# A change to a kernel

A Trainium2 kernel in Tile for eight cores. Each change is traced through the code before it is run; then its result is given, and at the end why.

## The inputs

From the reference program:

~~~python
D_MODEL = 1024
BATCH = 1
SEQ = 256
DEPTH = 1
GRID_W = 64
RET_HEADS = 4
RET_DK = 64
RET_DV = 64
NAT_HEADS = 4
NAT_DIM = 64
NAT_KH = 8
NAT_KW = 16
HGRN_HEADS = 4
HGRN_DK = 64
HGRN_DV = 64
DIFF_HEADS = 4
DIFF_DQK = 64
DIFF_DV = 128
N_BRANCH = 4
CHUNK = 64
Q_BLOCK = 128
N_EXPERTS = 64
TOP_K = 8
N_GROUPS = 8
TOPK_GROUPS = 4
EXPERT_HIDDEN = 256
SHARED_HIDDEN = 256
ROUTED_SCALE = 2.5
MOE_BLOCK = 128
EPS = 1e-5
MASK_VALUE = -1e30
ALPHA = (2.0 * DEPTH) ** 0.25
BETA = (8.0 * DEPTH) ** -0.25
RET_QK = RET_HEADS * RET_DK
RET_V = RET_HEADS * RET_DV
NAT_W = NAT_HEADS * NAT_DIM
HGRN_K = HGRN_HEADS * HGRN_DK
HGRN_V = HGRN_HEADS * HGRN_DV
DIFF_QK = DIFF_HEADS * 2 * DIFF_DQK
DIFF_V = DIFF_HEADS * DIFF_DV
SPLITS = (RET_QK, RET_QK, RET_V, RET_V,
          NAT_W, NAT_W, NAT_W,
          HGRN_K, HGRN_K, HGRN_K, HGRN_V, HGRN_V,
          DIFF_QK, DIFF_QK, DIFF_V)
IN_WIDTH = sum(SPLITS)
kernel_name = 'hybrid_gated_encoder_block'
def setup_float32(seed: int = 0) -> dict:
    key = jax.random.key(0)
    ks = iter(jax.random.split(key, 32))
    nrm = lambda shape, scale: scale * jax.random.normal(next(ks), shape, jnp.float32)
    L, D = DEPTH, D_MODEL
    return {
        'x': nrm((BATCH, SEQ, D), 1.0),
        'ln_in_g': 1.0 + nrm((D,), 0.02),
        'ln_in_b': nrm((D,), 0.02),
        'w_in': nrm((L, D, IN_WIDTH), D ** -0.5),
        'w_gate': nrm((L, D, N_BRANCH * D), D ** -0.5),
        'b_gate': nrm((L, N_BRANCH * D), 0.1),
        'w_br_ret': nrm((L, RET_V, D), RET_V ** -0.5),
        'w_br_nat': nrm((L, NAT_W, D), NAT_W ** -0.5),
        'w_br_hgrn': nrm((L, HGRN_V, D), HGRN_V ** -0.5),
        'w_br_diff': nrm((L, DIFF_V, D), DIFF_V ** -0.5),
        'w_out': nrm((L, D, D), BETA * D ** -0.5),
        'ret_gn': 1.0 + nrm((L, RET_HEADS, RET_DV), 0.02),
        'nat_rpb': nrm((L, NAT_HEADS, 2 * NAT_KH - 1, 2 * NAT_KW - 1), 0.1),
        'hgrn_lb': nrm((L, 2, HGRN_K), 1.0),
        'hgrn_gn': 1.0 + nrm((L, HGRN_HEADS, HGRN_DV), 0.02),
        'diff_lambda': nrm((L, 4, DIFF_DQK), 0.1),
        'diff_subln': 1.0 + nrm((L, DIFF_HEADS, DIFF_DV), 0.02),
        'ln1_g': 1.0 + nrm((L, D), 0.02),
        'ln1_b': nrm((L, D), 0.02),
        'w_router': nrm((L, D, N_EXPERTS), D ** -0.5),
        'router_bias': nrm((L, N_EXPERTS), 0.01),
        'w_e_gate': nrm((L, N_EXPERTS, D, EXPERT_HIDDEN), D ** -0.5),
        'w_e_up': nrm((L, N_EXPERTS, D, EXPERT_HIDDEN), D ** -0.5),
        'w_e_down': nrm((L, N_EXPERTS, EXPERT_HIDDEN, D), BETA * EXPERT_HIDDEN ** -0.5),
        'w_s_gate': nrm((L, D, SHARED_HIDDEN), D ** -0.5),
        'w_s_up': nrm((L, D, SHARED_HIDDEN), D ** -0.5),
        'w_s_down': nrm((L, SHARED_HIDDEN, D), BETA * SHARED_HIDDEN ** -0.5),
        'ln2_g': 1.0 + nrm((L, D), 0.02),
        'ln2_b': nrm((L, D), 0.02),
    }
def setup_float32(seed=0):
    import zlib
    import numpy as np
    out = dict(_drawn_inputs(seed))
    spreads = {}
    factors = {'ret_gn': 3.95,
     'nat_rpb': 3.574,
     'hgrn_gn': 4.619,
     'diff_subln': 3.894,
     'ln2_g': 3.112,
     'ln2_b': 2.739}
    for name, (base, spread) in spreads.items():
        noise = np.random.default_rng([zlib.crc32(name.encode()), seed]).standard_normal(out[name].shape)
        drawn = base * np.exp(spread * noise) if base else spread * noise
        out[name] = jnp.asarray(drawn.astype(out[name].dtype))
    for name, factor in factors.items():
        out[name] = (out[name] * factor).astype(out[name].dtype)
    return out
def setup_inputs():
    return {k: jnp.asarray(v).astype(jnp.bfloat16) for k, v in setup_float32(0).items()}
~~~

## The kernel

This version passes the check below. Parts that the changes do not touch are left out, as marked.

~~~python
import math
from contextlib import ExitStack
import concourse.bass as bass
from concourse import mybir
BF = mybir.dt.bfloat16
F32 = mybir.dt.float32
F16 = mybir.dt.float16
I32 = mybir.dt.int32
U16 = mybir.dt.uint16
AF = mybir.ActivationFunctionType
OP = mybir.AluOpType
AXX = mybir.AxisListType.X
G8 = [list(range(8))]
AX = ("core_a", "core_b", "hbm")
EPS = 1e-5
ALPHA = 2.0 ** 0.25
SL = 64
NB = 256 // SL - 1
NL = 6
SLOTS = [(0, 1024, 64), (256, 1280, 64), (2048, 3072, 128), (2304, 3136, 128), (768, 3584, 128),
         (2816, 3648, 128), (512, 1536, 64), (2560, 4096, 128), (1792, 4160, 128)]
def input_shard_spec():
    e = (None, AX, None, None)
    return {
        "w_e_gate": e, "w_e_up": e, "w_e_down": e,
        "w_br_ret": (None, None, AX), "w_br_nat": (None, None, AX),
        "w_br_hgrn": (None, None, AX), "w_br_diff": (None, None, AX),
        "w_out": (None, AX, None),
        "w_s_gate": (None, None, AX), "w_s_up": (None, None, AX), "w_s_down": (None, AX, None),
    }
def kernel(tc, ins, outs):
    with ExitStack() as st:
        _body(st, tc, ins, outs)
def _body(st, tc, ins, outs):
    nc = tc.nc
    V, A, PE, PL, SP = nc.vector, nc.scalar, nc.tensor, nc.gpsimd, nc.sync
    cp = st.enter_context(tc.sbuf_pool(name="cp", bufs=1))
    wk = st.enter_context(tc.sbuf_pool(name="wk", bufs=2))
    ps = st.enter_context(tc.psum_pool(name="ps", bufs=8))
    def T(shape, dt, name, tag=None):
        return cp.tile(shape, dt, name=name, tag=tag or name)
    def PS(name, dt=F32):
        return ps.tile([128, 512 if dt == F32 else 1024], dt, name=name, tag="ps")
# ... lines 44 to 49 left out
    warm = T([128, 256], F16, "warm")
    for i, v in enumerate((id16, idb)):
        PL.memset(v[:], 0.0)
        tc.keep_in_program_order(PL.affine_select(out=v[:], in_=v[:], pattern=[[1, 128]], compare_op=OP.not_equal, fill=1.0, base=0, channel_multiplier=-1))
# ... lines 54 to 59 left out
    A.dma_start(out=rows[0:8, :], in_=ins["ln_in_g"][:].rearrange("(k p) -> k p", p=128))
    A.dma_start(out=rows[8:16, :], in_=ins["ln_in_b"][:].rearrange("(k p) -> k p", p=128))
    xo = T([128, 256], BF, "xo")
    for t in range(2):
        A.dma_start(out=xo[t * 64:(t + 1) * 64, :], in_=ins["x"][0, bass.ds(pid * 16 + t * 128, 16), :].rearrange("pp (q j) -> q pp j", q=4))
# ... lines 65 to 69 left out
    def bulk(out, in_, depth=4):
        d = SP.dma_start(out=out, in_=in_)
        if len(chain) >= depth:
            tc.add_manual_dep(d.ins, chain[-depth].ins.name,
                              mybir.DependencyInfo(mybir.DependencyClass.Sync, mybir.DependencyReason.DATA),
                              reason="limit the transfers in flight")
        chain.append(d)
# ... lines 77 to 102 left out
    def load_expert(e):
        for hf in range(2):
            ks = slice(hf * 4, hf * 4 + 4)
            bulk(weg(e)[:, ks, :], ins["w_e_gate"][0, e].rearrange("(k p) n -> p k n", p=128)[:, ks, :])
            bulk(weu(e)[:, ks, :], ins["w_e_up"][0, e].rearrange("(k p) n -> p k n", p=128)[:, ks, :])
        for hf in range(2):
            bulk(wed(e)[:, hf, :], ins["w_e_down"][0, e].rearrange("(k p) n -> p k n", p=128)[:, hf, :])
# ... lines 110 to 114 left out
    V.memset(antf[:], 0.0)
    PL.affine_select(out=antf[:], in_=antf[:], pattern=[[1, 128]], compare_op=OP.not_equal, fill=1.0, base=-127, channel_multiplier=1)
    anti = T([128, 128], BF, "anti")
    V.memset(anti[:], 0.0)
    for hb in range(2):
        PL.affine_select(out=anti[:], in_=anti[:], pattern=[[1, 128]], compare_op=OP.not_equal, fill=1.0, base=-63 - 128 * hb, channel_multiplier=1)
    scr = wall[:, 5, :].bitcast(F32)
    dist = scr[:, 0:512].bitcast(I32)
    PL.iota(dist.rearrange("p (a b) -> p a b", a=2), [[-128, 2], [1, 256]], base=0, channel_multiplier=-1)
    jj = wk.tile([128, 64], I32, name="jj", bufs=1)
    ii = wk.tile([128, 64], I32, name="ii", bufs=1)
    PL.iota(jj[:], [[0, 64]], base=0, channel_multiplier=1)
    PL.iota(ii[:].rearrange("p (a b) -> p a b", a=2), [[0, 2], [1, 32]], base=0, channel_multiplier=0)
    cji = wk.tile([128, 64], I32, name="cji", bufs=1)
    PL.iota(cji[:], [[1, 64]], base=0, channel_multiplier=0)
    bsi = T([128, 129], I32, "bsi")
    PL.iota(bsi[:, 0:128].rearrange("p (a b c) -> p a b c", a=2, b=4), [[64, 2], [0, 4], [1, 16]], base=0, channel_multiplier=0)
    PL.iota(bsi[:, 128:129], [[0, 1]], base=0, channel_multiplier=1)
    one16 = T([128, 128], F16, "one16")
    V.memset(one16[:], 1.0)
    tri = T([128, 128], F16, "tri")
    PL.affine_select(out=tri[:], in_=one16[:], pattern=[[1, 128]], compare_op=OP.is_gt, fill=0.0, base=0, channel_multiplier=-1)
    ioi = T([128, NB + 1, SL], I32, "ioi")
    PL.iota(ioi[:].rearrange("p a s -> p (a s)"), [[1, (NB + 1) * SL]], base=-1000, channel_multiplier=0)
    PL.dma_start(out=rows[16:48, :], in_=ins["b_gate"][0].rearrange("(k p) -> k p", p=128))
    PL.dma_start(out=rows[48:52, :], in_=ins["diff_subln"][0])
    PL.dma_start(out=rows[52:56, 0:64], in_=ins["ret_gn"][0])
    PL.dma_start(out=rows[52:56, 64:128], in_=ins["hgrn_gn"][0])
    rpb = T([128, 2, 4, 64], BF, "rpb")
    for r in range(4):
# ... lines 145 to 147 left out
        src = _reap(src[:, a0:a0 + 64], [[1, 64], [31, 4], [1, 64]])
        PL.dma_start(out=rpb[64 * (r % 2):64 * (r % 2) + 64, r // 2, :, :], in_=src)
    lamb = T([128, 256], BF, "lamb")
    PL.dma_start(out=lamb[:], in_=ins["diff_lambda"][0].rearrange("a b -> (a b)").unsqueeze(0).to_broadcast([128, 256]))
    vecs = T([128, 6, 256], BF, "vecs")
    for i, n in enumerate(["ln_in_g", "ln_in_b", "ln1_g", "ln1_b", "ln2_g", "ln2_b"]):
        src = ins[n][:] if n.startswith("ln_in") else ins[n][0]
        for t in range(2):
            PL.dma_start(out=vecs[t * 64:(t + 1) * 64, i, :], in_=_reap(src, [[256, 4], [0, 16], [1, 256]]))
    rbb = T([128, 64], BF, "rbb")
    PL.dma_start(out=rbb[:], in_=ins["router_bias"][0:1, :].to_broadcast([128, 64]))
    def keep_warm(n):
        w = PS("w")
        for i in range(n):
            tc.keep_in_program_order(PE.matmul(w[:, 0:256], lhsT=warm[:, 0:128], rhs=warm[:], start=True, stop=True))
    st6 = T([128, 2, 2, 6], F32, "st6")
    mv = T([128, 2, 2], F32, "mv")
    lnv = T([128, 2], F32, "lnv")
    rstd = T([128, 2], F32, "rstd")
    xn = T([128, 2, 1024], F16, "xn", "rv")
    for t in range(2):
        for c in range(2):
            V.bn_stats(st6[:, t, c, :], x_sb[:, t, c * 512:(c + 1) * 512])
        V.bn_aggr(mv[:, t, :], st6[:, t, :, :].rearrange("p a b -> p (a b)"))
        A.activation(lnv[:, t:t + 1], mv[:, t, 1:2], AF.Ln, bias=epst[:])
        A.activation(rstd[:, t:t + 1], lnv[:, t:t + 1], AF.Exp, scale=-0.5)
        V.tensor_scalar(xn[:, t, :], x_sb[:, t, :], mv[:, t, 0:1], rstd[:, t:t + 1], op0=OP.subtract, op1=OP.mult)
    keep_warm(14)
    colp = PS("colp", BF)
    PE.transpose(colp[:, 0:16], rows[0:16, :], idb[0:16, 0:16])
    cols = T([128, 64], F32, "cols")
    V.tensor_copy(cols[:, 0:16], colp[:, 0:16])
    hT = T([128, 8, 256], F16, "hT", "hT")
    tps = [PS("tpv", F16), PS("tpa", F16), PS("tpw", F16)]
    where = {0: (0, 0), 1: (0, 1), 2: (0, 2), 3: (0, 3), 4: (2, 0), 5: (1, 0), 6: (1, 1), 7: (1, 2)}
    KO = (0, 5, 1, 2, 6, 3, 7, 4)
    for t in range(2):
        for k in KO:
            i, c = where[k]
            c0 = c * 256 + t * 128
            PE.transpose(tps[i][:, c0:c0 + 128], xn[:, t, k * 128:(k + 1) * 128], id16[:])
    for k in KO:
        i, c = where[k]
        i = tps[i][:, c * 256:c * 256 + 256]
        if k < 5:
            V.tensor_scalar(hT[:, k, :], i, cols[:, k:k + 1], cols[:, 8 + k:9 + k], op0=OP.mult, op1=OP.add)
        else:
            A.activation(hT[:, k, :], i, AF.Identity, bias=cols[:, 8 + k:9 + k], scale=cols[:, k:k + 1])
    ln8 = T([128, 1], F32, "ln8")
    V.memset(ln8[:], -math.log(8.0))
    hc4 = T([128, 4, 3], F32, "hc4")
# ... lines 199 to 204 left out
    hcol = T([128, 6], F32, "hcol")
    def head_cols():
        colp2 = PS("colp2", BF)
        PE.transpose(colp2[:, 0:64], rows[:], idb[0:64, 0:64])
        V.tensor_copy(cols[:, 16:64], colp2[:, 16:64])
        V.tensor_scalar(hcol[:, 0:1], cols[:, bass.ds(h + 48, 1)], 0.8, None, op0=OP.mult)
        V.tensor_copy(hcol[:, 1:2], cols[:, bass.ds(h + 52, 1)])
        for b in range(4):
            V.tensor_scalar(hcol[:, 2 + b:3 + b], cols[:, bass.ds(pid + (16 + b * 8), 1)], -1.0, None, op0=OP.mult)
    thr = T([128, NL - 1], F32, "thr")
    for lv in range(1, NL):
        V.memset(thr[:, lv - 1:lv], float(2 ** (lv - 1)))
    ybuf = T([128, 2, 256], F16, "ybuf")
    V.memset(ybuf[:], 0.0)
    onesq = T([128, 128], BF, "onesq")
    gate = T([128, 4, 256], F16, "gate")
    gps = [PS("gp0"), PS("gp1")]
    for g in gps:
        V.memset(g[:, 0:1], 0.0)
    def gate_mm(b, ks):
        for k in ks:
            tc.keep_in_program_order(PE.matmul(gps[b // 2][:, (b % 2) * 256:(b % 2 + 1) * 256], lhsT=wgt[:, k, b, :], rhs=hT[:, k, :],
                                               start=(k == 0), stop=(k == 7)))
    def gates(half):
        hb = slice(half * 2, half * 2 + 2)
        lg = scr[:, 2048:3072].rearrange("p (b n) -> p b n", b=4)
        for b in (half * 2, half * 2 + 1):
            A.activation(lg[:, b, :], gps[half][:, (b % 2) * 256:(b % 2 + 1) * 256], AF.Exp, bias=hcol[:, 2 + b:3 + b], scale=-1.0)
        A.activation(lg[:, hb, :], lg[:, hb, :], AF.Ln, bias=1.0)
        A.activation(gate[:, hb, :], lg[:, hb, :], AF.Exp, scale=-1.0)
    def rms_tail(oall, g_col, out, mult):
        osq = wk.tile([128, 256], BF, name="osq", bufs=1)
        A.activation(osq[:], oall, AF.Square)
        msp = PS("msp")
        PE.matmul(msp[:, 0:256], lhsT=onesq[:], rhs=osq[:], start=True, stop=True)
        rs = wk.tile([128, 256], F32, name="rs", bufs=1)
        if mult is not None:
            tt = wk.tile([128, 256], F32, name="tt", tag="sg2", bufs=1)
            V.scalar_tensor_tensor(tt[:], oall, g_col, mult, op0=OP.mult, op1=OP.mult)
        A.activation(rs[:], msp[:, 0:256], AF.Ln, bias=epst[:])
        A.activation(rs[:], rs[:], AF.Exp, scale=-0.5)
        if mult is None:
            V.scalar_tensor_tensor(out, oall, g_col, rs[:], op0=OP.mult, op1=OP.mult)
        else:
            V.tensor_tensor(out, tt[:], rs[:], op=OP.mult)
    def proj(out, s, n, rhs_of_k):
        for k in KO:
            PE.matmul(out, lhsT=wq[:, k, s:s + n, :].rearrange("p s n -> p (s n)"), rhs=rhs_of_k(k), start=(k == KO[0]), stop=(k == KO[-1]))
# ... lines 253 to 257 left out
    def own_norm(z, g, b, outs_, warm=0):
        s6 = wk.tile([128, 6], F32, name="s6")
        tc.keep_in_program_order(V.bn_stats(s6[:], z))
        m2 = wk.tile([128, 2], F32, name="m2")
        V.bn_aggr(m2[:], s6[:])
        V.scalar_tensor_tensor(m2[:, 1:2], m2[:, 0:1], m2[:, 0:1], m2[:, 1:2], op0=OP.mult, op1=OP.add)
        sp = PS("stp")
        PE.matmul(sp[:, 0:2], lhsT=bsel[:], rhs=m2[:], start=True, stop=True)
        keep_warm(warm)
        m3 = wk.tile([128, 2], F32, name="m3")
        V.tensor_copy(m3[:], sp[:, 0:2])
        rs1 = wk.tile([128, 1], F32, name="rs1")
        V.scalar_tensor_tensor(rs1[:], m3[:, 0:1], m3[:, 0:1], m3[:, 1:2], op0=OP.mult, op1=OP.subtract)
        zn = wk.tile([128, 256], F32, name="zn", tag="PQ6", bufs=1)
        A.activation(rs1[:], rs1[:], AF.Ln, bias=epst[:], scale=-1.0)
        V.scalar_tensor_tensor(zn[:], z, m3[:, 0:1], g, op0=OP.subtract, op1=OP.mult)
        A.activation(rs1[:], rs1[:], AF.Exp, scale=-0.5)
        for o in outs_:
            V.scalar_tensor_tensor(o, zn[:], rs1[:], b, op0=OP.mult, op1=OP.add)
    def split16(v, hl):
        V.tensor_copy(hl[0][:], v[:])
        V.tensor_tensor(hl[1][:], v[:], hl[0][:], op=OP.subtract)
    ah = T([128, 256], F32, "ah")
    ahl = [T([128, 256], F16, "ah_hi"), T([128, 256], F16, "ah_lo")]
    def own_in():
        own_norm(xo[:], vecs[:, 0, :], vecs[:, 1, :], [ah[:]], warm=12)
        V.tensor_scalar(ah[:], ah[:], ALPHA, None, op0=OP.mult)
        split16(ah, ahl)
    fwd = lambda k: hT[:, k, :]
    rev = lambda k: hT[:, k, ::-1]
    qk = T([64, 2, 256], F16, "qk")
    vt = T([128, 2, 192], F16, "vt")
    with tc.If(pid < 4) as arm:
        V.memset(onesq[:], 0.0)
        V.memset(onesq[0:64, 0:64], 1.0 / 64)
        V.memset(onesq[64:128, 64:128], 1.0 / 64)
        V.tensor_scalar(jj[:], jj[:], 31, None, op0=OP.bitwise_and)
        xr = wk.tile([128, 64], I32, name="xr", bufs=1)
        V.tensor_tensor(xr[:], ii[:], jj[:], op=OP.bitwise_xor)
        gt = wk.tile([128, 64], F32, name="gt", bufs=1)
        V.tensor_tensor(gt[:], ii[:], jj[:], op=OP.is_gt)
        xf = wk.tile([128, 64], F32, name="xf", bufs=1)
        V.tensor_copy(xf[:], xr[:])
        V.tensor_tensor(xf[:], xf[:], gt[:], op=OP.mult)
        lm = wk.tile([128, NL, 64], U16, name="lm", bufs=1)
        V.tensor_scalar(lm[:, 0, :], xr[:], 0.0, None, op0=OP.is_equal)
        V.tensor_tensor(lm[:, 1:NL, :], xf[:].unsqueeze(1).to_broadcast([128, NL - 1, 64]),
                        thr[:].unsqueeze(2).to_broadcast([128, NL - 1, 64]), op=OP.is_ge)
        dm = wall[:, 6, 4096:5120].bitcast(F32)
        dz = scr[:, 512:1024]
        V.tensor_scalar(dz, dist, hc[:, 1:2], None, op0=OP.mult)
        V.scalar_tensor_tensor(dm, dist, hc[:, 0:1], dz, op0=OP.mult, op1=OP.min)
        A.activation(dm, dm, AF.Exp, bias=ln8[:])
        V.tensor_scalar(dz, dist, 0.0, 0.125, op0=OP.is_equal, op1=OP.mult)
        V.tensor_tensor(dm, dm, dz, op=OP.add)
        fp = PS("fp")
        proj(fp[0:64, 0:256], 2, 1, fwd)
        proj(fp[64:128, 0:256], 3, 1, rev)
        proj(fp[0:64, 256:512], 8, 1, fwd)
        proj(fp[64:128, 256:512], 8, 1, rev)
        fe = wall[:, 6, 5120:6144].bitcast(F32)
        fh = (slice(0, 256), slice(256, 512))
        for c in fh:
            A.activation(fe[:, c], fp[:, c], AF.Exp, scale=-1.0)
        for c in fh:
            A.activation(fe[:, c], fe[:, c], AF.Ln, bias=1.0)
        for c in fh:
            A.activation(fe[:, c], fe[:, c], AF.Exp, scale=-1.0)
        uu = fe[:, 0:256]
        q0 = wk.tile([128, 256], F16, name="q0", bufs=1)
        PQ = [wk.tile([128, 2, 256], F16, name=f"PQ{i}", tag=f"PQ{i}", bufs=1) for i in range(8)]
        QL, PR = [p[:, 0, :] for p in PQ], [p[:, 1, :] for p in PQ]
        V.tensor_scalar(QL[0], uu, -1.0, 1.0, op0=OP.mult, op1=OP.add)
        V.tensor_tensor(q0[:], fp[:, 256:512], fe[:, 256:512], op=OP.mult)
        V.tensor_tensor(PR[0], q0[:], uu, op=OP.mult)
        rp = PS("rp")
        proj(rp[0:64, 0:256], 0, 1, fwd)
        proj(rp[0:64, 256:512], 1, 1, fwd)
        V.tensor_copy(qk[:].rearrange("p a b -> p (a b)"), rp[0:64, :])
        vp = PS("vp")
        for t in range(2):
            for k in range(8):
                PE.matmul(vp[:, t * 192:t * 192 + 128], lhsT=hT[:, k, t * 128:(t + 1) * 128],
                          rhs=wq[:, k, 6:8, :].rearrange("p s n -> p (s n)"), start=(k == 0), stop=(k == 7))
        A.copy(vt[:, :, 0:128], vp[:, 0:384].rearrange("p (a b) -> p a b", a=2)[:, :, 0:128])
        vr = PS("vr")
        for t in range(2):
            PE.matmul(vr[:, t * 64:t * 64 + 64], lhsT=antf[:], rhs=vt[:, 1 - t, 64:128], start=True, stop=True)
        A.copy(vt[:, :, 128:192], vr[:, 0:128].rearrange("p (a b) -> p a b", a=2))
        gp2 = PS("gp2")
        proj(gp2[:, 0:256], 4, 2, fwd)
        sg = wk.tile([128, 256], F32, name="sg", tag="sg", bufs=1)
        A.activation(sg[:], gp2[:, 0:256], AF.Exp, scale=-1.0)
        A.activation(sg[:], sg[:], AF.Ln, bias=1.0)
        A.activation(sg[:], sg[:], AF.Exp, scale=-1.0)
        V.tensor_tensor(sg[:], gp2[:, 0:256], sg[:], op=OP.mult)
        head_cols()
        S32 = [wk.tile([128, 2, 32], F16, name=f"S32{d}", bufs=1) for d in range(2)]
        S128 = [wk.tile([128, 2, 128], F16, name=f"S128{d}", bufs=1) for d in range(2)]
        SX = [wk.tile([128, 128], F16, name=f"SX{d}", bufs=1) for d in range(2)]
        for d in range(2):
            V.memset(S32[d][:], 0.0)
            V.memset(S128[d][:], 0.0)
        def small_level(lv, K, Q):
            for d in range(2):
                lp = PS(f"lp{d}")
                ln = slice(64 * d, 64 * d + 64)
                for t in range(2):
                    for b in range(4):
                        c0 = t * 128 + b * 32
                        PE.matmul(lp[32 * b:32 * b + 32, t * 32:(t + 1) * 32], lhsT=K[ln, c0:c0 + 32], rhs=Q[ln, c0:c0 + 32],
                                  start=True, stop=True, skip_group_check=True)
                V.copy_predicated(S32[d][:].rearrange("p a b -> p (a b)"), lm[:, lv, :], lp[:, 0:64])
        small_level(0, QL[0], q0[:])
        tot = uu
        for lv in range(8):
            B = 1 << lv
            K, Q = QL[lv], PR[lv]
            if lv < 5:
                small_level(lv + 1, K, Q)
            elif lv == 5:
                for d in range(2):
                    lp = PS(f"lp{d}")
                    ln = slice(64 * d, 64 * d + 64)
                    for t in range(2):
                        for m in range(2):
                            c0 = t * 128 + m * 64
                            PE.matmul(lp[64 * m:64 * m + 32, t * 32:(t + 1) * 32], lhsT=K[ln, c0:c0 + 32], rhs=Q[ln, c0 + 32:c0 + 64],
                                      start=True, stop=True, skip_group_check=True)
                    for m in range(2):
                        A.copy(S128[d][64 * m:64 * m + 32, :, 64 * m + 32:64 * m + 64],
                               lp[64 * m:64 * m + 32, 0:64].rearrange("p (t i) -> p t i", t=2))
            elif lv == 6:
                for d in range(2):
                    lp = PS(f"lp{d}")
                    ln = slice(64 * d, 64 * d + 64)
                    for t in range(2):
                        PE.matmul(lp[0:64, t * 64:(t + 1) * 64], lhsT=K[ln, t * 128:t * 128 + 64], rhs=Q[ln, t * 128 + 64:t * 128 + 128],
                                  start=True, stop=True, skip_group_check=True)
                    A.copy(S128[d][0:64, :, 64:128], lp[0:64, 0:128].rearrange("p (t i) -> p t i", t=2))
            else:
                for d in range(2):
                    lp = PS(f"lp{d}")
                    ln = slice(64 * d, 64 * d + 64)
                    PE.matmul(lp[:, 0:128], lhsT=K[ln, 0:128], rhs=Q[ln, 128:256], start=True, stop=True)
                    A.copy(SX[d][:], lp[:, 0:128])
            gate_mm(lv // 2, range(lv % 2 * 4, lv % 2 * 4 + 4))
            if lv == 7:
                break
            nb = 128 // B
            pq = lambda l, o, du: _reap(PQ[l][:, 0, o:256], [PQ[l][:].ap[0], [256 + du, 2], [2 * B, nb], [1, B]])
            tf = _reap(tot[:, 1:2], [tot.ap[0], [-1, 2], [2, nb], [0, B]])
            V.tensor_tensor(pq(lv + 1, 0, B), pq(lv, 0, B), tf, op=OP.mult)
            A.copy(pq(lv + 1, B, -B), pq(lv, B, -B))
            tv = tot.rearrange("p (n s) -> p n s", s=2)
            if lv < 6:
                nt = wk.tile([128, nb], F32, name=f"tot{lv}", bufs=1)
                V.tensor_tensor(nt[:], tv[:, :, 0], tv[:, :, 1], op=OP.mult)
                tot = nt[:]
            if lv == 4:
                for d in range(2):
                    for b in range(4):
                        (A.copy if d == 0 else V.tensor_copy)(S128[d][32 * b:32 * b + 32, :, 32 * b:32 * b + 32], S32[d][32 * b:32 * b + 32, :, :])
        op_ = PS("op_")
        for half in range(2):
            o = op_[64:128, half * 128:(half + 1) * 128]
            for d in range(2):
                t = half if d == 0 else 1 - half
                vs = slice(64 + 64 * d, 128 + 64 * d)
                step = 1 if d == 0 else -1
                PE.matmul(o, lhsT=vt[:, t, vs], rhs=S128[d][:, t, ::step], start=(d == 0), stop=(d == 1 and t == 0), skip_group_check=True)
                if t == 1:
                    PE.matmul(o, lhsT=vt[:, 0, vs], rhs=SX[d][:, ::step], start=False, stop=(d == 1), skip_group_check=True)
        sp_ = PS("sp_")
        for t in range(2):
            PE.matmul(sp_[:, t * 256:(t + 1) * 256], lhsT=qk[:, 1, t * 128:(t + 1) * 128], rhs=qk[:, 0, :], start=True, stop=True)
        s16 = wk.tile([128, 512], F16, name="s16", bufs=1)
        V.tensor_tensor(s16[:], sp_[:], dm, op=OP.mult)
        for t in range(2):
            PE.matmul(op_[0:64, 0:256], lhsT=vt[:, t, 0:64], rhs=s16[:, t * 256:(t + 1) * 256], start=(t == 0), stop=(t == 1))
        oall = op_[:, 0:256]
        rms_tail(oall, hcol[:, 1:2], ybuf[:, 0, :], sg[:])
    with arm.Else():
        V.memset(onesq[:], 1.0 / 128)
        db = wk.tile([128, 512], BF, name="db", tag="PQ5", bufs=1)
        dd = scr[:, 512:1024]
        V.tensor_scalar(dd, dist, hc[:, 2:3], None, op0=OP.mult)
        V.scalar_tensor_tensor(db[:], dd, -1.0, dd, op0=OP.mult, op1=OP.min)
        cpi = wk.tile([128, 1], I32, name="cpi", bufs=1)
        V.tensor_copy(cpi[:], jj[:, 0:1])
        V.tensor_scalar(cpi[:], cpi[:], 63, None, op0=OP.bitwise_and)
        cpf = wk.tile([128, 1], F32, name="cpf", bufs=1)
        V.tensor_copy(cpf[:], cpi[:])
        V.tensor_scalar(cpf[:], cpf[:], -1.0, 55.0, op0=OP.mult, op1=OP.add)
        V.tensor_scalar(cpf[:], cpf[:], 0.0, 48.0, op0=OP.max, op1=OP.min)
        cjf = wk.tile([128, 64], F32, name="cjf", bufs=1)
        V.tensor_copy(cjf[:], cji[:])
        V.tensor_scalar(cjf[:], cjf[:], cpf[:], None, op0=OP.subtract)
        c1 = wk.tile([128, 64], F32, name="c1", bufs=1)
        V.tensor_scalar(c1[:], cjf[:], 0.0, None, op0=OP.is_ge)
        cm = wk.tile([128, 64], U16, name="cm", bufs=1)
        V.scalar_tensor_tensor(cm[:], cjf[:], 16.0, c1[:], op0=OP.is_lt, op1=OP.mult)
        nb8 = wk.tile([128, 8, 64], BF, name="nb8", tag="PQ3", bufs=1)
        V.memset(nb8[:], -8e30)
        r8 = wk.tile([128, 8, 64], BF, name="r8", tag="PQ4", bufs=1)
        V.tensor_scalar(r8[:], rpb[:].rearrange("p a b c -> p (a b) c"), 8.0, None, op0=OP.mult)
        V.copy_predicated(nb8[:], cm[:].unsqueeze(1).to_broadcast([128, 8, 64]), r8[:])
        lp_ = wk.tile([128, 2, 64], F32, name="lp_", bufs=1)
        lv4 = lamb[:].rearrange("p (a b c) -> p a b c", a=2, b=2)
        V.tensor_tensor(lp_[:], lv4[:, :, 0, :], lv4[:, :, 1, :], op=OP.mult)
        ls = wk.tile([128, 2], F32, name="ls", bufs=1)
        V.tensor_reduce(ls[:], lp_[:], axis=AXX, op=OP.add)
        A.activation(ls[:], ls[:], AF.Exp)
        lam = wk.tile([128, 1], F32, name="lam", bufs=1)
        V.scalar_tensor_tensor(lam[:], ls[:, 0:1], 0.2, ls[:, 1:2], op0=OP.add, op1=OP.subtract)
        qp = PS("qp")
        proj(qp[:, 0:256], 2, 2, fwd)
        proj(qp[:, 256:512], 4, 2, fwd)
        dqk = wk.tile([128, 2, 256], F16, name="dqk", bufs=1)
        V.tensor_copy(dqk[:].rearrange("p a b -> p (a b)"), qp[:])
        rp = PS("rp")
        proj(rp[0:64, 0:256], 0, 1, fwd)
        proj(rp[0:64, 256:512], 1, 1, fwd)
        A.copy(qk[:].rearrange("p a b -> p (a b)"), rp[0:64, :])
        sc = [PS(f"sc{m}") for m in range(3)]
        for m in range(3):
            for t in range(2):
                o = sc[m][:, t * 256:(t + 1) * 256]
                i0 = t * 128
                if m == 2:
                    PE.matmul(o, lhsT=qk[:, 0, i0:i0 + 128], rhs=qk[:, 1, :], start=True, stop=False)
                    PE.matmul(o, lhsT=anti[:], rhs=nb8[:, t * 4:t * 4 + 4, :].rearrange("p a b -> p (a b)"), start=False, stop=True)
                else:
                    ln = slice(64 * m, 64 * m + 64)
                    PE.matmul(o, lhsT=dqk[ln, 0, i0:i0 + 128], rhs=dqk[ln, 1, :], start=True, stop=False)
                    PE.matmul(o, lhsT=idb[:], rhs=db[:, t * 256:(t + 1) * 256], start=False, stop=True)
        vp = PS("vp")
        for t in range(2):
            for k in range(8):
                PE.matmul(vp[:, t * 192:t * 192 + 192], lhsT=hT[:, k, t * 128:(t + 1) * 128],
                          rhs=wq[:, k, 6:9, :].rearrange("p s n -> p (s n)"), start=(k == 0), stop=(k == 7))
        A.copy(vt[:].rearrange("p a b -> p (a b)"), vp[:, 0:384])
        for b in range(3):
            gate_mm(b, range(8))
        head_cols()
        mx = wk.tile([128, 3, 2], F32, name="mx", bufs=1)
        rsum = wk.tile([128, 3, 2], F32, name="rsum", bufs=1)
        ex = [wk.tile([128, 2, 256], F16, name=f"ex{m}", tag=f"PQ{m}", bufs=1) for m in range(3)]
        for m in range(3):
            V.tensor_reduce(mx[:, m, :], sc[m][:].rearrange("p (a b) -> p a b", a=2), axis=AXX, op=OP.max)
            V.tensor_scalar(mx[:, m, :], mx[:, m, :], -0.125, None, op0=OP.mult)
            for t in range(2):
                A.activation(ex[m][:, t, :], sc[m][:, t * 256:(t + 1) * 256], AF.Exp, bias=mx[:, m, t:t + 1], scale=0.125,
                             accum_out=rsum[:, m, t:t + 1])
            V.reciprocal(rsum[:, m, :], rsum[:, m, :])
        V.tensor_scalar(rsum[:, 1, :], rsum[:, 1, :], lam[:], None, op0=OP.mult)
        pT = wall[:, 6, 5120:6144].bitcast(F16).rearrange("p (a b c) -> p a b c", a=2, b=2)
        for w, m in enumerate((0, 2)):
            tpp = PS("tpp", F16)
            for t in range(2):
                if m == 0:
                    V.tensor_scalar(ex[1][:, t, :], ex[1][:, t, :], rsum[:, 1, t:t + 1], None, op0=OP.mult)
                    V.scalar_tensor_tensor(ex[0][:, t, :], ex[0][:, t, :], rsum[:, 0, t:t + 1], ex[1][:, t, :], op0=OP.mult, op1=OP.subtract)
                else:
                    V.tensor_scalar(ex[2][:, t, :], ex[2][:, t, :], rsum[:, 2, t:t + 1], None, op0=OP.mult)
                for jt in range(2):
                    PE.transpose(tpp[:, jt * 256 + t * 128:jt * 256 + t * 128 + 128], ex[m][:, t, jt * 128:(jt + 1) * 128], id16[:])
            (V.tensor_copy if w == 0 else A.copy)(pT[:, w, :, :].rearrange("p a b -> p (a b)"), tpp[:, 0:512])
        gate_mm(3, range(4))
        pv = PS("pv")
        pn = PS("pn")
        for jt in range(2):
            PE.matmul(pv[:, 0:256], lhsT=vt[:, jt, 64:192], rhs=pT[:, 0, jt, :], start=(jt == 0), stop=(jt == 1))
        for jt in range(2):
            PE.matmul(pn[0:64, 0:256], lhsT=vt[:, jt, 0:64], rhs=pT[:, 1, jt, :], start=(jt == 0), stop=(jt == 1))
        gate_mm(3, range(4, 8))
        V.tensor_copy(ybuf[0:64, 1, :], pn[0:64, 0:256])
        rms_tail(pv[:, 0:256], hcol[:, 0:1], ybuf[:, 0, :], None)
    yall = T([128, 8, 2, 256], F16, "yall", "yall")
    with tc.collective(replica_groups=G8, shared_outs=[yall[:]], sems=1) as cc:
        (r0,) = cc.sems
        i0 = cc.remote_dma_broadcast_einops(yall[:, :, 0, :], ybuf[:, 0, :], remote_sem=r0, repeat="R p f -> S p R f")
        i1 = cc.remote_dma_broadcast_einops(yall[0:64, :, 1, :], ybuf[0:64, 1, :], remote_sem=r0, repeat="R p f -> S p R f")
        cc.wait_inc(r0, 32, acquire=[yall[:]])
    for half in range(2):
        gates(half)
    keep_warm(16)
    for e in range(5, 8):
        load_expert(e)
    mb = [PS("mb0"), PS("mb1")]
    for c in range(4):
        f, l = c == 0, c == 3
        PE.matmul(mb[0][:, 0:256], lhsT=wA[0:64, c, :], rhs=yall[0:64, c, 0, :], start=f, stop=l, skip_group_check=True)
        PE.matmul(mb[1][:, 0:256], lhsT=wA[64:128, c, :], rhs=yall[64:128, c, 0, :], start=f, stop=l, skip_group_check=True)
    for c in range(4):
        f, l = c == 0, c == 3
        PE.matmul(mb[1][:, 256:512], lhsT=wD[:, c, :], rhs=yall[:, 4 + c, 0, :], start=f, stop=l, skip_group_check=True)
    for c in range(4):
        f, l = c == 0, c == 3
        PE.matmul(mb[0][:, 256:512], lhsT=wN[:, c, :], rhs=yall[0:64, 4 + c, 1, :], start=f, stop=l, skip_group_check=True)
    m16 = T([128, 256], F16, "m16")
    def to_owners(name, evac, mid, res):
        pm = T([128, 2, 1024], F16, "pm" + name, "pm")
        rv = T([128, 8, 256], F16, "rv" + name, "rv")
        evac(pm)
        sm = PS("sm" + name)
        with tc.collective(replica_groups=G8, shared_outs=[rv[:]], sems=1) as cc:
            (r,) = cc.sems
            cc.remote_dma_broadcast_einops(rv[:], pm[:], remote_sem=r, rearrange="R (S pp) t (q j) -> S (t q pp) R j",
                                           sizes=dict(pp=16, q=4))
            cc.wait_inc(r, 16, acquire=[rv[:]])
        mid()
        rs_ = [v[:] for v in res] + [rv[:, r, :] for r in range(8)]
        for i, v in enumerate(rs_):
            PE.matmul(sm[:, 0:256], lhsT=id16[:], rhs=v, start=(i == 0), stop=(i == len(rs_) - 1))
        return sm
    def evac_m(pm):
        for t in range(2):
            ts = slice(t * 128, t * 128 + 128)
            mg = [wk.tile([128, 2, 128], F16, name=f"mg{a}") for a in range(2)]
            for a in range(2):
                V.tensor_tensor(mg[a][:], mb[a][:].rearrange("p (b n) -> p b n", b=2)[:, :, ts], gate[:, 2 * a:2 * a + 2, ts], op=OP.mult)
            V.tensor_tensor(mg[0][:], mg[0][:], mg[1][:], op=OP.add)
            V.tensor_tensor(m16[:, ts], mg[0][:, 0, :], mg[0][:, 1, :], op=OP.add)
            for n in range(2):
                pp = PS("pmp")
                PE.matmul(pp[:], lhsT=m16[:, ts], rhs=wo[:, n * 512:(n + 1) * 512], start=True, stop=True)
                (A.copy if (n == 0 or t == 0) else V.tensor_copy)(pm[:, t, n * 512:(n + 1) * 512], pp[:])
    sm = to_owners("1", evac_m, own_in, ahl)
    h16 = T([128, 256], F16, "h16")
    h1 = T([128, 256], F32, "h1")
    own_norm(sm[:, 0:256], vecs[:, 2, :], vecs[:, 3, :], [h16[:], h1[:]])
    V.tensor_scalar(h1[:], h1[:], ALPHA, None, op0=OP.mult)
    h1l = [T([128, 256], F16, "h1_hi"), T([128, 256], F16, "h1_lo")]
    split16(h1, h1l)
    htm = T([128, 2, 1024], F16, "htm", "yall")
    with tc.collective(replica_groups=G8, shared_outs=[htm[:]], sems=1) as cc:
        (r,) = cc.sems
# ... lines 596 to 598 left out
    for e in range(2):
# ... lines 600 to 604 left out
        for c in range(2):
            (V.tensor_copy if e == 0 else A.copy)(
                hTb[:].rearrange("p (c k e) n -> p e c k n", e=2, c=2)[:, e, c], tq[:, c * 512:(c + 1) * 512].rearrange("p (k n) -> p k n", k=2))
    hk = lambda k: hTb[:, k, :]
    hkt = lambda k, t: hTb[:, k, t * 128:(t + 1) * 128]
    iom = T([128, NB + 1, SL], F32, "iom")
    V.tensor_copy(iom[:], ioi[:])
# ... lines 612 to 615 left out
    sc_ = T([128, 128], F32, "sc_")
    A.activation(sc_[:], lgp[:, 0:128], AF.Exp, scale=-1.0)
    A.activation(sc_[:], sc_[:], AF.Ln, bias=1.0)
    A.activation(sc_[:], sc_[:], AF.Exp, scale=-1.0)
    tc.keep_in_program_order(A.preload_act_table_set("silu_and_others"))
    bi = T([128, 2, 64], F32, "bi")
    V.tensor_tensor(bi[:], sc_[:].rearrange("p (t e) -> p t e", t=2), rbb[:].unsqueeze(1).to_broadcast([128, 2, 64]), op=OP.add)
    D = [[PS(f"D{t}{n}") for n in range(2)] for t in range(2)]
    sgp = PS("gps")
# ... lines 625 to 627 left out
    ssl = wk.tile([32, 256], F16, name="ssl", bufs=1)
    A.activation(ssl[:], sgp[0:32, 0:256], AF.Silu)
    shid = wk.tile([32, 256], F16, name="shid", bufs=1)
# ... lines 631 to 666 left out
    def weights():
        V.tensor_scalar(ws[:], ws[:], 1e-20, None, op0=OP.add)
        V.reciprocal(ws[:], ws[:])
        for t in range(2):
            V.tensor_scalar(cl16[:, t, :], mk_[:, t, bass.ds(pid * 8, 8)], ws[:, t:t + 1], 2.5, op0=OP.mult, op1=OP.mult)
# ... lines 672 to 680 left out
    P = T([128, 2, 8, SL], F16, "P")
# ... lines 682 to 695 left out
        V.max_index(out=idx[:], in_max=top[:], in_values=cnt[:, 0:8])
# ... lines 697 to 710 left out
    PT = T([128, 4, 2, 128], F16, "PT")
    def gather(hf):
        for k2 in range(4):
            gp_ = PS("gps")
            for kk in range(2):
                k = k2 * 2 + kk
                for t in range(2):
                    PE.matmul(gp_[:, kk * 4 * SL:(kk + 1) * 4 * SL], lhsT=htm[:, t, k * 128:(k + 1) * 128],
                              rhs=P[:, t, 4 * hf:4 * hf + 4, :].rearrange("p e s -> p (e s)"), start=(t == 0), stop=(t == 1))
            (A.copy if k2 % 2 == 0 else V.tensor_copy)(xg[:, hf, 2 * k2:2 * k2 + 2, :].rearrange("p k n -> p (k n)"), gp_[:, 0:8 * SL])
# ... lines 721 to 735 left out
    def gate_up(p):
# ... lines 737 to 745 left out
        sl = wk.tile([128, 4 * SL], F32, name="sl", tag=f"PQ{p % 2}", bufs=1)
        A.activation(sl[:], gu[:, 0:4 * SL], AF.Silu)
        hids[p] = wk.tile([128, 2, 2, SL], F16, name="hid", tag=f"PQ{2 + p % 2}", bufs=1)
        V.tensor_tensor(hids[p][:].rearrange("p a b c -> p (a b c)"), gu[:, 4 * SL:8 * SL], sl[:], op=OP.mult)
    def down(p):
        ys[p] = wk.tile([128, 1024], F16, name="y", tag=f"y{p % 2}", bufs=1)
        for n in range(2):
            yp = PS("yp")
            for ht in range(2):
                for i in range(2):
                    PE.matmul(yp[SL * i:SL * i + SL, :], lhsT=hids[p][:, i, ht, :], rhs=wed(2 * p + i)[:, ht, n * 512:(n + 1) * 512],
                              start=(ht == 0), stop=(ht == 1), skip_group_check=True)
            if n == 0:
                V.tensor_scalar(ys[p][0:2 * SL, 0:512], yp[0:2 * SL, :], wsl[0:2 * SL, p:p + 1], None, op0=OP.mult)
            else:
                A.activation(ys[p][0:2 * SL, 512:1024], yp[0:2 * SL, :], AF.Copy, scale=wsl[0:2 * SL, p:p + 1])
    def scatter(p, last):
        for t in range(2):
            for n in range(2):
                PE.matmul(D[t][n][:], lhsT=PT[0:2 * SL, p, t, :], rhs=ys[p][0:2 * SL, n * 512:(n + 1) * 512], start=False, stop=last, skip_group_check=True)
    def extra_steps(e, blk):
        X = {}
        def w1(shape, dt, name):
            return wk.tile(shape, dt, name=name, bufs=1)
        def pick():
            P2 = X["P2"] = w1([128, 2, SL], F16, "P2")
            io = iom[:, bass.ds(blk, 1), :].rearrange("p a s -> p (a s)")
            V.tensor_tensor(P2[:], io.unsqueeze(1).to_broadcast([128, 2, SL]), pos[:, :, bass.ds(e, 1)].to_broadcast([128, 2, SL]), op=OP.is_equal)
            X["c2"] = w1([128, 2], F16, "c2")
            V.tensor_copy(X["c2"][:].unsqueeze(2), cl16[:, :, bass.ds(e, 1)])
# ... lines 776 to 793 left out
        def gu():
            g_ = PS("gu")
            for u in range(2):
                for ht in range(2):
                    c0 = u * 2 * SL + ht * SL
                    for k in range(8):
                        o0 = u * 2048 + k * 256 + ht * 128
                        PE.matmul(g_[:, c0:c0 + SL], lhsT=wall[:, bass.ds(e, 1), o0:o0 + 128].rearrange("p a n -> p (a n)"), rhs=X["xg"][:, k, :],
                                  start=(k == 0), stop=(k == 7))
            sl = w1([128, 2 * SL], F32, "sl2")
            A.activation(sl[:], g_[:, 0:2 * SL], AF.Silu)
            X["hid"] = w1([128, 2, SL], F16, "hid2")
            V.tensor_tensor(X["hid"][:].rearrange("p a b -> p (a b)"), g_[:, 2 * SL:4 * SL], sl[:], op=OP.mult)
        def dn():
            y2 = X["y"] = w1([SL, 1024], F16, "y2")
            for n in range(2):
                yp = PS("yp")
                for ht in range(2):
                    o0 = 4096 + ht * 1024 + n * 512
                    PE.matmul(yp[0:SL, :], lhsT=X["hid"][:, ht, :], rhs=wall[:, bass.ds(e, 1), o0:o0 + 512].rearrange("p a n -> p (a n)"),
                              start=(ht == 0), stop=(ht == 1))
                if n == 0:
                    V.tensor_scalar(y2[:, 0:512], yp[0:SL, :], X["ws"][:], None, op0=OP.mult)
                else:
                    A.activation(y2[:, 512:1024], yp[0:SL, :], AF.Copy, scale=X["ws"][:])
        def back():
            for t in range(2):
                for n in range(2):
                    PE.matmul(D[t][n][:], lhsT=X["PT"][:, t * 128:(t + 1) * 128], rhs=X["y"][:, n * 512:(n + 1) * 512], start=False, stop=False, skip_group_check=True)
# ... lines 823 to 850 left out
            with tc.If(cu > 0):
                for f in extra_steps(u % 8, u // 8 + 1):
                    f()
    scatter(3, True)
    def evac_f(pm):
        for t in range(2):
            for n in range(2):
                (V.tensor_copy if n == 0 else A.copy)(pm[:, t, n * 512:(n + 1) * 512], D[t][n][:])
        tc.keep_in_program_order(A.preload_act_table_set("natural_log_exp_and_others"))
    sm2 = to_owners("2", evac_f, lambda: keep_warm(12), h1l)
    ov = T([128, 256], BF, "ov")
    own_norm(sm2[:, 0:256], vecs[:, 4, :], vecs[:, 5, :], [ov[:]])
    oa = T([128, 2, 1024], BF, "oa", "hT")
    with tc.collective(replica_groups=G8, shared_outs=[oa[:]], sems=1) as cc:
        (r,) = cc.sems
        cc.remote_dma_broadcast_einops(oa[:], ov[:], remote_sem=r, repeat="R (t q pp) j -> S (R pp) t (q j)", sizes=dict(t=2, q=4, pp=16))
        cc.wait_inc(r, 16, acquire=[oa[:]])
    SP.dma_start(out=outs[0][0].rearrange("(t p) d -> p t d", p=128), in_=oa[:])
def _reap(ap, dims):
    return bass.AP(tensor=ap.tensor, offset=ap.offset, ap=[list(d) for d in dims], runtime_checks=ap.runtime_checks)
~~~

## The check

Each version is built for the chip and then run in the instruction-level simulator with its race detector on. The run must end, and the outputs must be finite and agree with the reference within bounds. A version can fail by a data race, a semaphore race, a deadlock, NaN or inf, wrong values, a read of memory that it has not written, or a refusal by the build. The simulator fills memory that was never written with NaN and refuses most reads of bytes that still belong to an earlier tile. Tile gives a tile its slot at its first write; tiles of one tag take their slots in the order in which the code first writes them, while other ready work may be reordered; a deadlock over slots is found when the kernel is built.

## Change 1, to the kernel above

~~~diff
--- before.py
+++ after.py
@@ -156,8 +156,10 @@
             PL.dma_start(out=vecs[t * 64:(t + 1) * 64, i, :], in_=_reap(src, [[256, 4], [0, 16], [1, 256]]))
     rbb = T([128, 64], BF, "rbb")
     PL.dma_start(out=rbb[:], in_=ins["router_bias"][0:1, :].to_broadcast([128, 64]))
+    wps = [PS("w0")]
+    V.memset(wps[0][:, 0:1], 0.0)
     def keep_warm(n):
-        w = PS("w")
+        w = wps[0]
         for i in range(n):
             tc.keep_in_program_order(PE.matmul(w[:, 0:256], lhsT=warm[:, 0:128], rhs=warm[:], start=True, stop=True))
     st6 = T([128, 2, 2, 6], F32, "st6")
@@ -186,6 +188,8 @@
             i, c = where[k]
             c0 = c * 256 + t * 128
             PE.transpose(tps[i][:, c0:c0 + 128], xn[:, t, k * 128:(k + 1) * 128], id16[:])
+        if t == 0:
+            keep_warm(6)
     for k in KO:
         i, c = where[k]
         i = tps[i][:, c * 256:c * 256 + 256]
@@ -280,7 +284,7 @@
     ah = T([128, 256], F32, "ah")
     ahl = [T([128, 256], F16, "ah_hi"), T([128, 256], F16, "ah_lo")]
     def own_in():
-        own_norm(xo[:], vecs[:, 0, :], vecs[:, 1, :], [ah[:]], warm=12)
+        own_norm(xo[:], vecs[:, 0, :], vecs[:, 1, :], [ah[:]], warm=4)
         V.tensor_scalar(ah[:], ah[:], ALPHA, None, op0=OP.mult)
         split16(ah, ahl)
     fwd = lambda k: hT[:, k, :]
@@ -344,14 +348,6 @@
         for t in range(2):
             PE.matmul(vr[:, t * 64:t * 64 + 64], lhsT=antf[:], rhs=vt[:, 1 - t, 64:128], start=True, stop=True)
         A.copy(vt[:, :, 128:192], vr[:, 0:128].rearrange("p (a b) -> p a b", a=2))
-        gp2 = PS("gp2")
-        proj(gp2[:, 0:256], 4, 2, fwd)
-        sg = wk.tile([128, 256], F32, name="sg", tag="sg", bufs=1)
-        A.activation(sg[:], gp2[:, 0:256], AF.Exp, scale=-1.0)
-        A.activation(sg[:], sg[:], AF.Ln, bias=1.0)
-        A.activation(sg[:], sg[:], AF.Exp, scale=-1.0)
-        V.tensor_tensor(sg[:], gp2[:, 0:256], sg[:], op=OP.mult)
-        head_cols()
         S32 = [wk.tile([128, 2, 32], F16, name=f"S32{d}", bufs=1) for d in range(2)]
         S128 = [wk.tile([128, 2, 128], F16, name=f"S128{d}", bufs=1) for d in range(2)]
         SX = [wk.tile([128, 128], F16, name=f"SX{d}", bufs=1) for d in range(2)]
@@ -368,6 +364,14 @@
                         PE.matmul(lp[32 * b:32 * b + 32, t * 32:(t + 1) * 32], lhsT=K[ln, c0:c0 + 32], rhs=Q[ln, c0:c0 + 32],
                                   start=True, stop=True, skip_group_check=True)
                 V.copy_predicated(S32[d][:].rearrange("p a b -> p (a b)"), lm[:, lv, :], lp[:, 0:64])
+        gp2 = PS("gp2")
+        proj(gp2[:, 0:256], 4, 2, fwd)
+        sg = wk.tile([128, 256], F32, name="sg", tag="sg", bufs=1)
+        A.activation(sg[:], gp2[:, 0:256], AF.Exp, scale=-1.0)
+        A.activation(sg[:], sg[:], AF.Ln, bias=1.0)
+        A.activation(sg[:], sg[:], AF.Exp, scale=-1.0)
+        V.tensor_tensor(sg[:], gp2[:, 0:256], sg[:], op=OP.mult)
+        head_cols()
         small_level(0, QL[0], q0[:])
         tot = uu
         for lv in range(8):
@@ -385,7 +389,7 @@
                             PE.matmul(lp[64 * m:64 * m + 32, t * 32:(t + 1) * 32], lhsT=K[ln, c0:c0 + 32], rhs=Q[ln, c0 + 32:c0 + 64],
                                       start=True, stop=True, skip_group_check=True)
                     for m in range(2):
-                        A.copy(S128[d][64 * m:64 * m + 32, :, 64 * m + 32:64 * m + 64],
+                        (A.copy if d == 0 else V.tensor_copy)(S128[d][64 * m:64 * m + 32, :, 64 * m + 32:64 * m + 64],
                                lp[64 * m:64 * m + 32, 0:64].rearrange("p (t i) -> p t i", t=2))
             elif lv == 6:
                 for d in range(2):
@@ -394,14 +398,21 @@
                     for t in range(2):
                         PE.matmul(lp[0:64, t * 64:(t + 1) * 64], lhsT=K[ln, t * 128:t * 128 + 64], rhs=Q[ln, t * 128 + 64:t * 128 + 128],
                                   start=True, stop=True, skip_group_check=True)
-                    A.copy(S128[d][0:64, :, 64:128], lp[0:64, 0:128].rearrange("p (t i) -> p t i", t=2))
+                    (A.copy if d == 0 else V.tensor_copy)(S128[d][0:64, :, 64:128], lp[0:64, 0:128].rearrange("p (t i) -> p t i", t=2))
             else:
                 for d in range(2):
                     lp = PS(f"lp{d}")
                     ln = slice(64 * d, 64 * d + 64)
                     PE.matmul(lp[:, 0:128], lhsT=K[ln, 0:128], rhs=Q[ln, 128:256], start=True, stop=True)
-                    A.copy(SX[d][:], lp[:, 0:128])
-            gate_mm(lv // 2, range(lv % 2 * 4, lv % 2 * 4 + 4))
+                    (A.copy if d == 0 else V.tensor_copy)(SX[d][:], lp[:, 0:128])
+            if lv < 4:
+                gate_mm(lv, range(8))
+            if lv == 5:
+                sp_ = PS("sp_")
+                for t in range(2):
+                    PE.matmul(sp_[:, t * 256:(t + 1) * 256], lhsT=qk[:, 1, t * 128:(t + 1) * 128], rhs=qk[:, 0, :], start=True, stop=True)
+                s16 = wk.tile([128, 512], F16, name="s16", bufs=1)
+                V.tensor_tensor(s16[:], sp_[:], dm, op=OP.mult)
             if lv == 7:
                 break
             nb = 128 // B
@@ -417,8 +428,10 @@
             if lv == 4:
                 for d in range(2):
                     for b in range(4):
-                        (A.copy if d == 0 else V.tensor_copy)(S128[d][32 * b:32 * b + 32, :, 32 * b:32 * b + 32], S32[d][32 * b:32 * b + 32, :, :])
+                        PL.tensor_copy(S128[d][32 * b:32 * b + 32, :, 32 * b:32 * b + 32], S32[d][32 * b:32 * b + 32, :, :])
         op_ = PS("op_")
+        for t in range(2):
+            PE.matmul(op_[0:64, 0:256], lhsT=vt[:, t, 0:64], rhs=s16[:, t * 256:(t + 1) * 256], start=(t == 0), stop=(t == 1))
         for half in range(2):
             o = op_[64:128, half * 128:(half + 1) * 128]
             for d in range(2):
@@ -428,13 +441,7 @@
                 PE.matmul(o, lhsT=vt[:, t, vs], rhs=S128[d][:, t, ::step], start=(d == 0), stop=(d == 1 and t == 0), skip_group_check=True)
                 if t == 1:
                     PE.matmul(o, lhsT=vt[:, 0, vs], rhs=SX[d][:, ::step], start=False, stop=(d == 1), skip_group_check=True)
-        sp_ = PS("sp_")
-        for t in range(2):
-            PE.matmul(sp_[:, t * 256:(t + 1) * 256], lhsT=qk[:, 1, t * 128:(t + 1) * 128], rhs=qk[:, 0, :], start=True, stop=True)
-        s16 = wk.tile([128, 512], F16, name="s16", bufs=1)
-        V.tensor_tensor(s16[:], sp_[:], dm, op=OP.mult)
-        for t in range(2):
-            PE.matmul(op_[0:64, 0:256], lhsT=vt[:, t, 0:64], rhs=s16[:, t * 256:(t + 1) * 256], start=(t == 0), stop=(t == 1))
+        keep_warm(3)
         oall = op_[:, 0:256]
         rms_tail(oall, hcol[:, 1:2], ybuf[:, 0, :], sg[:])
     with arm.Else():
@@ -541,7 +548,8 @@
         cc.wait_inc(r0, 32, acquire=[yall[:]])
     for half in range(2):
         gates(half)
-    keep_warm(16)
+    keep_warm(10)
+    own_in()
     for e in range(5, 8):
         load_expert(e)
     mb = [PS("mb0"), PS("mb1")]
@@ -572,18 +580,19 @@
             PE.matmul(sm[:, 0:256], lhsT=id16[:], rhs=v, start=(i == 0), stop=(i == len(rs_) - 1))
         return sm
     def evac_m(pm):
+        tt_ = lambda *a, **k: tc.keep_in_program_order(V.tensor_tensor(*a, **k))
         for t in range(2):
             ts = slice(t * 128, t * 128 + 128)
             mg = [wk.tile([128, 2, 128], F16, name=f"mg{a}") for a in range(2)]
             for a in range(2):
-                V.tensor_tensor(mg[a][:], mb[a][:].rearrange("p (b n) -> p b n", b=2)[:, :, ts], gate[:, 2 * a:2 * a + 2, ts], op=OP.mult)
-            V.tensor_tensor(mg[0][:], mg[0][:], mg[1][:], op=OP.add)
-            V.tensor_tensor(m16[:, ts], mg[0][:, 0, :], mg[0][:, 1, :], op=OP.add)
+                tt_(mg[a][:], mb[a][:].rearrange("p (b n) -> p b n", b=2)[:, :, ts], gate[:, 2 * a:2 * a + 2, ts], op=OP.mult)
+            tt_(mg[0][:], mg[0][:], mg[1][:], op=OP.add)
+            tt_(m16[:, ts], mg[0][:, 0, :], mg[0][:, 1, :], op=OP.add)
             for n in range(2):
                 pp = PS("pmp")
                 PE.matmul(pp[:], lhsT=m16[:, ts], rhs=wo[:, n * 512:(n + 1) * 512], start=True, stop=True)
                 (A.copy if (n == 0 or t == 0) else V.tensor_copy)(pm[:, t, n * 512:(n + 1) * 512], pp[:])
-    sm = to_owners("1", evac_m, own_in, ahl)
+    sm = to_owners("1", evac_m, lambda: keep_warm(14), ahl)
     h16 = T([128, 256], F16, "h16")
     h1 = T([128, 256], F32, "h1")
     own_norm(sm[:, 0:256], vecs[:, 2, :], vecs[:, 3, :], [h16[:], h1[:]])
@@ -857,7 +866,10 @@
             for n in range(2):
                 (V.tensor_copy if n == 0 else A.copy)(pm[:, t, n * 512:(n + 1) * 512], D[t][n][:])
         tc.keep_in_program_order(A.preload_act_table_set("natural_log_exp_and_others"))
-    sm2 = to_owners("2", evac_f, lambda: keep_warm(12), h1l)
+    def keep_warm2():
+        wps[0] = PS("w1")
+        keep_warm(14)
+    sm2 = to_owners("2", evac_f, keep_warm2, h1l)
     ov = T([128, 256], BF, "ov")
     own_norm(sm2[:, 0:256], vecs[:, 4, :], vecs[:, 5, :], [ov[:]])
     oa = T([128, 2, 1024], BF, "oa", "hT")
~~~

### Trace

1. Hunks in diff order.
 - `wps = [PS("w0")]` with `V.memset(wps[0][:, 0:1], 0.0)`: one tile of tag "ps" (8 bufs, one bank each). `keep_warm` writes it instead of a fresh tile.
 - `keep_warm(6)` between the t=0 and t=1 transposes.
 - `own_in` has warm=4 instead of 12.
 - Arm `pid < 4`: gp2/sg/`head_cols()` move below the memsets of S32 and S128 and the `small_level` definition.
 - Evacuations for d=1 at levels 5, 6 and 7 go to V.
 - `gate_mm(lv, range(8))` runs for lv<4. sp_/s16 move to lv 5. The S32 to S128 copies move to PL.
 - The op_[0:64] group moves ahead of op_[64:128], and `keep_warm(3)` precedes `rms_tail`.
 - After the gates: `keep_warm(10)`, `own_in()`.
 - `evac_m` keeps four V operations per t in order. mid of "1" becomes `keep_warm(14)`.
 - mid of "2" takes a new tile "w1".

2. Does a long-lived w0 starve the bank pool before the arms? Live there are w0, colp and tps[0..2]: five. Then gps[0] and gps[1] get their first write through `V.memset(g[:, 0:1], 0.0)`, at most seven, and colp and tps are released by copies that need no later bank. Eight is not exceeded.

3. Slots in arm 0. Fixed holders are w0, gp0 and gp1, so five slots rotate. First-write order is now fp, rp, vp, vr, gp2, colp2, then the lp0/lp1 pairs, sp_ in lv 5, op_, msp.
 - fp is freed by q0's multiply, rp by the qk copy, vp by the vt copy, vr by its copy, gp2 by the last sg multiply, colp2 by the cols copy.
 - Each releasing instruction depends only on tiles written earlier, so every slot returns without a later bank.
 - Lv 0: lp0/lp1 of `small_level(0)`, then another pair. Lv 5: lp0, lp1, sp_ plus three fixed makes six. Lv 7: one pair. End: op_, msp plus three makes five.

4. Slots in the other arm. Fixed w0, gp0, gp1; then sc0, sc1, sc2 make six. vp and colp2 make eight at most while the sc tiles live. qp and rp are released by the dqk and qk copies, which precede the sc matmuls as their inputs. tpp waits for vp, colp2 or an sc tile; vp's copy and colp2's copy need no further bank. The eight-slot peak is exact and closes.

5. Is w0 still held when four D tiles are taken? After the memset, its writers are `keep_warm(14)` early, 6, 3, 10, 4 inside own_in, and 14 in mid of "1". After that, `own_norm(sm[:, 0:256], ...)` has warm=0, so `range(0)` issues nothing. Its last accessor therefore precedes the D writes and the slot comes back. For "2", `wps[0] = PS("w1")` gives a fresh tile first written by a matmul, after evac_f's reads of D were issued in code order; sm2 is written after w1. No late writer lands on the released w0.

6. Is w0 read before being written, or raced? No instruction reads it. V writes a 4-byte column; PE writes later. Both touch one tile, so the dependency is recorded. The Trainium skill's PSUM page states that matmuls start and complete in program order, so PE's repeated writes are ordered. Each is start and stop, in a bank no other live tile shares, so its cleared bits harm nobody.

7. `gate_mm(lv, range(8))`. gps[0] holds b=0 in columns 0-255 (lv 0), b=1 in 256-511 (lv 1); gps[1] holds b=2, 3 at lv 2, 3. start at k=0 clears the bank's bits, as the PSUM page says, but b=0 has already received k=7. All are kept in program order. Four levels cover b=0..3 with k=0..7, the same 32 products as eight levels of four. The sums are intact.

8. op_ order. First the op_[0:64, 0:256] pair (start t=0, stop t=1), quadrants 0-1. Then op_[64:128]: half 0: d=0,t=0 start; d=1,t=1 add; SX[1] add and stop. Half 1: d=0,t=1 start; SX[0] add; d=1,t=0 add and stop. Half 1's start clears bits of columns 0-127 in quadrants 2-3, whose group is finished. The first pair's clearing touches other quadrants only. Does `rms_tail` still see everything? It reads op_[:, 0:256] after all of these.

9. Moved sp_/s16. qk is written after rp, before the loop; dm is finished by the `dm + dz` add earlier in the arm. lv 5 is reached (break only at 7), so s16 exists before op_. The bytes of `wall[:, 6, 4096:5120]` are overwritten by `load_expert(6)` only after the arms, a tracked dependency.

10. PL copies. Operands are S128 and S32, fp16 SBUF on both sides, starting at partitions 0, 32, 64, 96. No PSUM operand, so GpSimd is legal. S32 is complete at lv 4: `small_level(5)` runs in that trip, last mask index 5 = NL-1. S128's diagonal 32-blocks are disjoint from the lv 5 blocks (rows 64m..+32, columns 64m+32..+64) and lv 6 block. The cores each read V-written bytes, behind a Tile wait; none of these PL copies reads another's output. The V copies from lp for d=1 read PSUM and write fp16 SBUF, which VectorE may do.

11. Moved gp2/sg/head_cols. The `small_level` body does not run at definition. sg is used at `rms_tail`; hcol in `rms_tail` and `gates`; both come later. `rows` was already loaded by DMAs before the arms.

12. `own_in()` earlier. xo, vecs, ah and ahl exist. bsel's definition is in left-out lines, but the last gap before this call ends above `own_norm`, and none lies between here and its old call. zn uses tag "PQ6" (bufs=1), whose earlier tile PQ[6] ends in arm 0; the old call had the same predecessor. stp takes a bank after gps are read: w0, stp, mb0, mb1 make four. ahl is written before sm's matmuls read it.

13. `evac_m`'s kept order is mg0, mg1, add, add, for t=0 then t=1. mg0/mg1 have bufs=2, so t=1 needs no release of t=0. The m16 slice precedes its matmul. Kept order agrees with dependency order; no cycle forms with own_in's earlier kept bn_stats.

14. Weighing: nothing found survives. The riskiest new access is w0, held through both arms; step 4's count of eight, with vp and colp2 freed without a further bank, closes it, and step 5 shows its release before D. The forecast is a pass, with residual doubt over the tight bank count.

Verdict before the run: it passes the check (chance of passing: 86 in 100).

### Result

The version passed the check.

## Why change 1 passed

A near version deadlocked:

~~~text
concourse.bass_interp.DeadlockException: Deadlock detected!
Tile gps_1821 (needed by I-1789, BassTileConditionalBlock from kernel.py::857) is waiting for a slot of tag 'ps' of pool 'ps' (bufs=8); only 5 of that tag's slots are held (by D00_1161, D01_1162, D10_1163, D11_1164, w0_250), but this control-flow block can't start until as many are free as its body uses.
If the tiles on a line above must be live at the same time, raise bufs= for their tag or give some of them another tag.
Core 0, ins I-1900, InstMatmult from kernel.py::774 deadlocked waiting for instruction I-1896, InstMatmult from kernel.py::831 to start in instruction I-1900
[cut]
~~~

From that version to this one:

~~~diff
--- before.py
+++ after.py
@@ -867,5 +867,8 @@
                 (V.tensor_copy if n == 0 else A.copy)(pm[:, t, n * 512:(n + 1) * 512], D[t][n][:])
         tc.keep_in_program_order(A.preload_act_table_set("natural_log_exp_and_others"))
-    sm2 = to_owners("2", evac_f, lambda: keep_warm(12), h1l)
+    def keep_warm2():
+        wps[0] = PS("w1")
+        keep_warm(14)
+    sm2 = to_owners("2", evac_f, keep_warm2, h1l)
     ov = T([128, 256], BF, "ov")
     own_norm(sm2[:, 0:256], vecs[:, 4, :], vecs[:, 5, :], [ov[:]])
~~~

The place most likely to break is the bank pool around the late conditional block that the message puts at line 857. By the diff's line numbers that is three lines above `with tc.If(cu > 0):`, in the left-out lines. Tag `ps` has eight slots, and in the near version `w0`, made by `wps = [PS("w0")]`, is one tile shared by every `keep_warm` call. A tile keeps its slot until its last accessor.

In the near version the last accessor was `lambda: keep_warm(12)` in `to_owners("2", ...)`, after the expert phase. So `w0` stayed held together with `D00`, `D01`, `D10` and `D11`. The message names exactly these five holders, which leaves three free slots, and says the control-flow block cannot start until as many slots are free as its body uses. The body's own need is not printed; by the message it exceeds three.

Neither side could give way. The four D tiles are read out only in `evac_f`, and `w0`'s last matmuls come in the later mid step, both after the block.

The line that keeps this version right is `wps[0] = PS("w1")` in `keep_warm2`. The late warm-up writes a fresh tile, so in the printed code `w0` ends at `lambda: keep_warm(14)` of `to_owners("1", ...)`; the following `own_norm` has warm=0. Four D tiles then leave four slots, and the run shows four suffice. The rule, a block waiting for all its body's slots, comes from the message.

On a chip. No chip run of this version is shown, and a pass in the simulator leaves that open.

The trace in hindsight. Step 5 decided it: it puts `w0`'s last accessor before the D writes and gives the late call its own `w1`. It omits the second half of the cause, that, as the message puts it, this control-flow block can't start until as many slots are free as its body uses, so the final ranking put the arms' count first.

Step 4's count recounts right: three fixed tiles, three sc, vp and colp2 make eight. Its word "exact" says more than the code shows, since whether all eight are live at once depends on release order; eight is an upper bound. Step 3's "Lv 5: lp0, lp1, sp_ plus three fixed makes six" recounts right.

Step 12 places `bsel` soundly, because no left-out lines lie between the new call and the old one. Its "stp takes a bank after gps are read" is code order only, since no printed dependency enforces it; with gp0 and gp1 still held its count is six instead of four, still within eight.

To carry over. When a per-call PSUM tile becomes one shared tile, find its last use and count it against the slots that every conditional block in between needs free at once, not merely one at a time.
